# A change to a kernel

A Trainium2 kernel in raw Bass. Each change is traced through the code before it is run; then its result is given, and at the end why.

## The inputs

From the reference program:

~~~python
D_MODEL = 2048
BATCH = 1
SEQ = 512
DEPTH = 2
N_META = 16
N_MIXERS = 2
EPS = 1e-6
A_INNER = 2 * D_MODEL
A_HEADS = 8
A_HEAD_IN = A_INNER // A_HEADS
A_DV = A_HEAD_IN
A_DQK = A_HEAD_IN // 2
A_CONV = 4
A_CHUNK = 64
B_HEAD_DIM = 128
B_HEADS = D_MODEL // B_HEAD_DIM
B_INNER = B_HEADS * B_HEAD_DIM
B_QBLOCK = 128
N_A = (DEPTH + 1) // 2
N_B = DEPTH // 2
kernel_name = 'hybrid_mlstm_fox_meta'
_drawn_inputs = setup_inputs
def setup_inputs(seed: int = 0) -> dict:
    key = jax.random.key(seed)
    ks = jax.random.split(key, 24)
    nrm = jax.random.normal
    f32 = jnp.float32
    x = nrm(ks[0], (BATCH, SEQ, D_MODEL), f32)
    meta_tokens = nrm(ks[1], (N_META, D_MODEL), f32)
    a_norm = 1.0 + 0.02 * nrm(ks[2], (N_A, D_MODEL), f32)
    a_w_in = nrm(ks[3], (N_A, D_MODEL, 3 * A_INNER), f32) * D_MODEL ** -0.5
    a_conv_w = nrm(ks[4], (N_A, A_CONV, A_INNER), f32) * A_CONV ** -0.5
    a_conv_b = 0.02 * nrm(ks[5], (N_A, A_INNER), f32)
    a_w_q = nrm(ks[6], (N_A, A_HEADS, A_HEAD_IN, A_DQK), f32) * A_HEAD_IN ** -0.5
    a_w_k = nrm(ks[7], (N_A, A_HEADS, A_HEAD_IN, A_DQK), f32) * A_HEAD_IN ** -0.5
    a_w_v = nrm(ks[8], (N_A, A_HEADS, A_HEAD_IN, A_DV), f32) * A_HEAD_IN ** -0.5
    gate_in = 2 * A_HEADS * A_DQK + A_HEADS * A_DV
    a_w_gate = nrm(ks[9], (N_A, gate_in, 2 * A_HEADS), f32) * gate_in ** -0.5
    b_in = 0.1 * nrm(ks[10], (N_A, A_HEADS), f32)
    b_fg = jnp.linspace(3.0, 6.0, A_HEADS, dtype=f32)[None, :] + 0.1 * nrm(ks[11], (N_A, A_HEADS), f32)
    a_b_gate = jnp.concatenate([b_in, b_fg], axis=-1)
    a_head_norm = 1.0 + 0.02 * nrm(ks[12], (N_A, A_INNER), f32)
    a_skip = 1.0 + 0.02 * nrm(ks[13], (N_A, A_INNER), f32)
    a_w_out = nrm(ks[14], (N_A, A_INNER, D_MODEL), f32) * A_INNER ** -0.5
    b_norm = 1.0 + 0.02 * nrm(ks[15], (N_B, D_MODEL), f32)
    b_w_in = nrm(ks[16], (N_B, D_MODEL, 4 * B_INNER + B_HEADS), f32) * D_MODEL ** -0.5
    b_b_f = 3.0 + 0.5 * nrm(ks[17], (N_B, B_HEADS), f32)
    b_q_norm = 1.0 + 0.02 * nrm(ks[18], (N_B, B_HEAD_DIM), f32)
    b_k_norm = 1.0 + 0.02 * nrm(ks[19], (N_B, B_HEAD_DIM), f32)
    b_w_out = nrm(ks[20], (N_B, B_INNER, D_MODEL), f32) * B_INNER ** -0.5
    final_norm = 1.0 + 0.02 * nrm(ks[21], (D_MODEL,), f32)
    return {'x': x, 'meta_tokens': meta_tokens,
            'a_norm': a_norm, 'a_w_in': a_w_in, 'a_conv_w': a_conv_w, 'a_conv_b': a_conv_b,
            'a_w_q': a_w_q, 'a_w_k': a_w_k, 'a_w_v': a_w_v, 'a_w_gate': a_w_gate, 'a_b_gate': a_b_gate,
            'a_head_norm': a_head_norm, 'a_skip': a_skip, 'a_w_out': a_w_out,
            'b_norm': b_norm, 'b_w_in': b_w_in, 'b_b_f': b_b_f, 'b_q_norm': b_q_norm,
            'b_k_norm': b_k_norm, 'b_w_out': b_w_out, 'final_norm': final_norm}
def setup_inputs(seed=0):
    import zlib
    import numpy as np
    out = dict(_drawn_inputs(seed))
    spreads = {}
    factors = {'a_conv_b': 3.274,
     'a_head_norm': 5.773,
     'a_skip': 8.0,
     'b_norm': 8.0,
     'b_q_norm': 8.0,
     'b_k_norm': 8.0,
     'final_norm': 2.764}
    for name, (base, spread) in spreads.items():
        noise = np.random.default_rng([zlib.crc32(name.encode()), seed]).standard_normal(out[name].shape)
        drawn = base * np.exp(spread * noise) if base else spread * noise
        out[name] = __import__('jax').numpy.asarray(drawn.astype(out[name].dtype))
    for name, factor in factors.items():
        out[name] = (out[name] * factor).astype(out[name].dtype)
    return out
~~~

## The kernel

This version passes the check below. Parts that the changes do not touch are left out, as marked.

~~~python
from contextlib import ExitStack
import concourse.bass as bass
from concourse import mybir
F32 = mybir.dt.float32
F32R = mybir.dt.float32r
ALU = mybir.AluOpType
ACT = mybir.ActivationFunctionType
AX_X = mybir.AxisListType.X
ds = bass.ds
P = 128
BANK = 512
def hybrid_trunk(nc, x, meta_tokens, a_norm, a_w_in, a_conv_w, a_conv_b, a_w_q, a_w_k, a_w_v,
                 a_w_gate, a_b_gate, a_head_norm, a_skip, a_w_out, b_norm, b_w_in, b_b_f,
                 b_q_norm, b_k_norm, b_w_out, final_norm, out):
    _, SEQ, D = x.shape
    META = meta_tokens.shape[0]
    T = META + SEQ
    HT = T // 2
    HS = SEQ // 2
    KT = D // P
    AI = a_w_in.shape[2] // 3
    AH, DV, DQK = a_w_q.shape[1], a_w_q.shape[2], a_w_q.shape[3]
    CT = DV // P
    QT = DQK // P
    NG = a_w_gate.shape[2]
    BH, BD = b_b_f.shape[1], b_q_norm.shape[1]
    TAPS = a_conv_w.shape[1]
    EPS = 1e-6
    S_TILES = [(0, META)] + [(META + P * i, P) for i in range(SEQ // P)]
    NS = len(S_TILES)
    NT = SEQ // P
    E_OFF = [sum(T - s for s, _ in S_TILES[:j]) for j in range(NS + 1)]
# ... lines 33 to 35 left out
    A3_0 = A2_0 + AH * A2_PER
    B1_0 = A3_0 + 2 * KT
    B2_0 = B1_0 + 1 + BH * B1_PER
# ... lines 39 to 45 left out
    FT = AI // P
    C_CW, C_CB = 0, TAPS * FT
# ... lines 48 to 53 left out
    with ExitStack() as ctx:
        def sb(name, shape, dt=F32, scope=ctx):
            return scope.enter_context(nc.sbuf_tensor(name, shape, dt))
        def sem(name):
            return ctx.enter_context(nc.semaphore(name))
# ... lines 59 to 64 left out
        y_d = dram("y_scratch", [P, FT * T])
# ... lines 66 to 68 left out
        XH = sb("xh", [P, KT, T], F32R)
        XL = sb("xl", [P, KT, T], F32R)
# ... lines 71 to 74 left out
        ones = sb("ones", [P, P])
        causal01 = sb("causal01", [P, P])
        par = sb("par", [P, NPAR])
        rstd = sb("rstd", [P, T])
        rtmp = sb("rtmp", [P, T])
        eps_t = sb("eps", [P, 1])
        sq = [sb(f"sq{i}", [P, T]) for i in range(2)]
# ... lines 82 to 84 left out
        hT0 = sb("h0", [P, KT, T], scope=s0)
        x_nat = sb("x_nat", [P, NT, D], scope=s0)
        meta_nat = sb("meta_nat", [META, D], scope=s0)
# ... lines 88 to 101 left out
        wg = sb("wg", [P, 2 * QT + CT, NG], scope=s1)
        gacc = sb("gacc", [NG, T], scope=s1)
        bg = sb("bg", [NG, 1], scope=s1)
        s1.close()
# ... lines 106 to 116 stand in the diff
        th2 = [sb(f"th2{i}", [P, T], scope=s2) for i in range(2)]
        mix = sb("mix", [P, T], scope=s2)
        gate2 = sb("gate2", [P, T], scope=s2)
        yb = [sb(f"yb{i}", [P, T], scope=s2) for i in range(2)]
        aT = sb("aT", [P, NS, AH], scope=s2)
        s2.close()
        s2g = ExitStack()
        gr = {n: sb(f"gr_{n}", [AH, T], scope=s2g)
# ... lines 125 to 132 stand in the diff
        Y = sb("y", [P, BH, SEQ], scope=s4)
        QR = sb("q_raw", [P, SEQ], scope=s4)
# ... lines 135 to 146 left out
        th4 = sb("th4", [P, SEQ], scope=s4)
# ... lines 148 to 154 left out
        hT5 = sb("h5", [P, KT, T], scope=s5)
        o_nat = [sb(f"o_nat{i}", [P, BANK], scope=s5) for i in range(2)]
        s5.close()
        mm = [ctx.enter_context(nc.psum_tensor(f"mm{i}", [P, 2 * BANK], F32)) for i in range(2)]
        ax = [ctx.enter_context(nc.psum_tensor(f"ax{i}", [P, 2 * BANK], F32)) for i in range(2)]
        def halves(ps, n=HT, rows=P):
            return ps[0:rows, :].rearrange("p (a n) -> p a n", a=2)[:, :, 0:n]
# ... lines 162 to 167 stand in the diff
        (x_loaded, par_loaded, const_ready, ident0, par_tr, par_ready, x_tr, h_copied, h_stored, h_loaded,
         sq_ready, sumsq_done, ln_ready, rstd_ready, xt_ready, xh_ready, xl_ready) = (sem(n) for n in (
            "x_loaded", "par_loaded", "const_ready", "ident0", "par_tr", "par_ready", "x_tr", "h_copied",
# ... lines 171 to 186 left out
        y_stored = [sem(f"y_stored{i}") for i in range(2)]
        y_loaded, h_acc, h_stored2, h_loaded2 = (sem(n) for n in ("y_loaded", "h_acc", "h_stored2", "h_loaded2"))
# ... lines 189 to 200 left out
        w_q = a_w_q[0].rearrange("h (k p) m -> p (h k) m", p=P)
        w_k = a_w_k[0].rearrange("h (k p) m -> p (h k) m", p=P)
# ... lines 203 to 208 stand in the diff
        @block.sync
        def _(sp):
            def load(b, par_, src, cols=P, tiles=KT, at=0, done=None):
# ... lines 212 to 217 left out
            def load_qkv(h, par_):
                b = qkv_block(h)
                load(b, par_, w_k[:, ds(h * CT, CT), :], DQK, CT, DQK, wk_raw_ready)
                sp.wait_ge(wk_raw_ready, h * 16 + 16)
                load(b, par_, w_q[:, ds(h * CT, CT), :], DQK, CT)
                load(b + 1, 1 - par_, w_v[:, ds(h * CT, CT), :], DV, CT)
                if not (isinstance(h, int) and h == 0):
# ... lines 225 to 230 stand in the diff
            sp.wait_ge(h_stored, 16)
            with sp.Fori(1, AH) as h:
# ... lines 233 to 256 left out
        def _(pool):
# ... lines 258 to 303 left out
            def load_v_floor(h):
                src = v_d[ds(h, 1)].rearrange("a p n -> (a p) n")
# ... lines 306 to 318 left out
            with pool.Fori(0, AH - 1) as h:
                pool.wait_ge(e_arg, h * NS + NS)
                load_negm(h + 1)
                pool.wait_ge(sc_done, h * NS + NS)
                load_qk(h + 1)
                pool.wait_ge(pv_done, h * (1 + CT) + (1 + CT))
# ... lines 325 to 335 stand in the diff
            pool.wait_ge(h_acc, 2 * KT)
            pool.dma_start(h_d, flat(hT3[:, :, :])).then_inc(h_stored2, 16)
# ... lines 338 to 347 left out
        def _(act):
            def round_w(b, par_):
                if isinstance(b, int) and b >= BLOCKS:
                    return
                act.wait_ge(w_raw_ready[par_], b * 8 + (16 - 8 * par_))
                if not (isinstance(b, int) and b < 2):
                    act.wait_ge(blk_done, b - 1)
                act.activation(w_hi[par_][:, :], w_raw[par_][:, :], ACT.Copy).then_inc(w_hi_ready, 1)
            def inv_sqrt(src, dst, scale, tmp, n, view, ln, done):
                act.activation(view(tmp), src, ACT.Ln, bias=eps_t[:, 0:1], scale=scale).then_inc(ln, 1)
                act.wait_ge(ln, n)
                act.activation(dst, tmp, ACT.Exp, scale=-0.5).then_inc(done, 1)
# ... lines 360 to 363 left out
                    (b_q_norm[0], 1, 2, KT), (b_k_norm[0], 1, 2, KT + 1)]
            for src, n, t, at in rows:
# ... lines 366 to 383 stand in the diff
                act.wait_ge(xt_ready, j + 1)
                act.activation(XH[:, j, :], xt0[j % 2][:, :], ACT.Copy).then_inc(xh_ready, 1)
# ... lines 386 to 388 left out
            def conv_tile(h, c, n, npar):
# ... lines 390 to 392 left out
                src = halves(mm[p])
# ... lines 394 to 400 left out
                act.activation(two(conv[p][:, :]), src, ACT.Identity,
                               bias=par[:, ds(h * CT + (C_CB + c), 1)],
                               scale=par[:, ds(h * CT + (C_CW + (TAPS - 1) * FT + c), 1)]).then_inc(cv_aff, 1)
# ... lines 404 to 422 left out
            with act.Fori(1, AH) as h:
                b0 = xm_block(h, 0)
# ... lines 425 to 437 left out
            act.activation(gr["floor"][:, :], gr["m"][:, :], ACT.Exp, scale=-1.0).then_inc(gexp, 1)
# ... lines 439 to 449 stand in the diff
                        act.wait_ge(e_arg, h * NS + NS)
                        act.activation(EW[0:META, 0:T], EW[0:META, 0:T], ACT.Exp).then_inc(e_ready, 1)
                        act.activation(EW[:, T:], EW[:, T:], ACT.Exp).then_inc(e_ready, 1)
                for c in range(CT):
                    act.wait_ge(g_ready, h * (2 * CT) + (CT + c + 1))
                    if c >= 2:
                        act.wait_ge(sumg_done, h * CT + (c - 1))
                    act.activation(sq[c % 2][:, :], G[:, c, :], ACT.Square).then_inc(sqg_ready, 1)
                for c in range(CT):
                    k = CT + c
# ... lines 460 to 475 stand in the diff
            for f in range(2):
                act.wait_ge(y_loaded, 16 * (f + 1))
                act.wait_ge(blk_done, A3_0 + f * KT)
                round_x(y_in, 1 + f)
# ... lines 480 to 493 stand in the diff
            act.wait_ge(f_row, 2)
            act.activation(fg["e"][:, :], fg["abs"][:, :], ACT.Exp, scale=-1.0).then_inc(fexp, 1)
# ... lines 496 to 504 left out
            def head_b1(h, first, attend):
                b = h * B1_PER + (B1_0 + 1)
                q0 = B1_0 + 1
# ... lines 508 to 515 stand in the diff
                        softmax_exp(h - 1, i)
                act.wait_ge(blk_done, b + 2)
                act.activation(two(KR[:, :]), halves(mm[1]), ACT.Copy).then_inc(qkv4_ev, 1)
                act.activation(two(sq[1][:, :]), halves(mm[1]), ACT.Square).then_inc(sq4_ready, 1)
# ... lines 520 to 525 left out
                act.activation(two(VT[:, :]), halves(mm[0]), ACT.Copy).then_inc(qkv4_ev, 1)
                round_w(b + 4, q0 % 2)
# ... lines 528 to 534 stand in the diff
                act.wait_ge(r4_ready, h * 2 + 1)
                inv_sqrt(ax[0][:, 0:SEQ], rq[:, :], 1.0 / BD, rtmp[:, 0:SEQ], h * 2 + 2, lambda t: t, ln4_ready, r4_ready)
                round_w(b + 5, (q0 + 1) % 2)
            head_b1(0, True, False)
            with act.Fori(1, BH) as h:
                head_b1(h, False, True)
            for i in range(NT):
# ... lines 542 to 557 stand in the diff
                    act.wait_ge(out_stored[n % 2], 16 * (n // 2))
                act.activation(o_nat[n % 2][:, :], ax[n % 2][:, 0:BANK], ACT.Copy).then_inc(o_ready, 1)
# ... lines 560 to 564 left out
        def _(dve):
            def low_w(b, par_):
                if isinstance(b, int) and b >= BLOCKS:
                    return
                dve.wait_ge(w_hi_ready, b + 1)
                dve.tensor_tensor(w_lo[par_][:, :], w_raw[par_][:, :], w_hi[par_][:, :].bitcast(F32),
                                  ALU.subtract).then_inc(w_lo_ready, 1)
# ... lines 572 to 578 left out
            def norm_tile(src, j, gain, xt, base):
                if j >= 2:
                    dve.wait_ge(xl_ready, xl_base + j - 1)
                dve.scalar_tensor_tensor(out=xt[j % 2][:, :], in0=src, scalar=gain, in1=rstd[:, :],
                                         op0=ALU.mult, op1=ALU.mult).then_inc(xt_ready, 1)
            def low_x(src, j, n=T):
# ... lines 585 to 590 stand in the diff
                if j < KT:
                    norm_tile(hT0[:, j, :], j, par[:, C_AN + j:C_AN + j + 1], xt0, 0)
# ... lines 593 to 639 left out
            with dve.Fori(1, AH) as h:
                b0 = xm_block(h, 0)
# ... lines 642 to 673 left out
            dve.tensor_tensor(gr["m"][:, :], gr["B"][:, :], gr["M"][:, :], ALU.add).then_inc(grow, 1)
            dve.tensor_scalar(gr["negm"][:, :], gr["M"][:, :], -1.0, None, ALU.mult).then_inc(grow, 1)
            dve.wait_ge(a_tr, 1)
# ... lines 677 to 719 stand in the diff
                    dve.scalar_tensor_tensor(out=G[:, c, :], in0=OT[:, c, :], scalar=1.0, in1=G[:, c, :],
                                             op0=ALU.add, op1=ALU.mult).then_inc(g_ready, 1)
                low_w(b + 6, 0)
                dve.wait_ge(rstd_ready, h + 2)
                dve.wait_ge(xc_loaded, h * 16 + 16)
                for c in range(CT):
# ... lines 726 to 732 left out
                    dve.scalar_tensor_tensor(out=mix[:, :], in0=xcl2[:, c, :],
                                             scalar=par[:, ds(h * CT + (C_SK + c), 1)], in1=mix[:, :],
                                             op0=ALU.mult, op1=ALU.add).then_inc(mix_ready, 1)
                    dve.wait_ge(th2_ready, h * CT + (c + 1))
                    dve.scalar_tensor_tensor(out=two(gate2[:, :]), in0=two(th2[c % 2][:, :]), scalar=1.0,
# ... lines 738 to 747 stand in the diff
                for j in range(KT):
                    low_x(y_in[:, j, :], j)
                dve.wait_ge(h_loaded, 16)
                with dve.Fori(0, KT // 2) as i:
                    for k in range(2):
# ... lines 753 to 756 left out
                        row = hT3[:, ds(i * 2 + k, 1), :].rearrange("p a (b n) -> p (a b) n", b=2)
# ... lines 758 to 784 left out
            def softmax_in(p_, i):
                w = S_TILES[i + 1][0] + P
                ps, at = ((ax[0], 0), (ax[0], BANK), (ax[1], 0), (ax[0], X0))[i]
                src = ps[:, at:at + w]
# ... lines 789 to 808 left out
            def take_pt(p_, i):
                dve.wait_ge(ptr_done, p_ * (NT + 1) + (i + 1))
                if i < NT:
                    w = (i + 1) * P
                    src = ax[1][:, 0:w] if i % 2 else ax[1][:, BANK:BANK + w]
# ... lines 814 to 816 left out
            def head_b1(h, proj, attend, p_):
                b = h * B1_PER + (B1_0 + 1)
                q0 = B1_0 + 1
# ... lines 820 to 837 left out
                if attend:
                    dve.wait_ge(pv4_done, p_ + 1)
                    row = Y[:, ds(p_, 1), :].rearrange("p a n -> p (a n)")
                    dve.scalar_tensor_tensor(out=row, in0=ax[1][:, BANK:BANK + SEQ], scalar=0.5, in1=row,
# ... lines 842 to 849 stand in the diff
                    dve.tensor_copy(vm4[:, :], ax[0][0:META, BANK:BANK + BD]).then_inc(vn4_ev, 1)
                    dve.wait_ge(r4_ready, h * 2 + 1)
                    dve.scalar_tensor_tensor(out=KH[:, :], in0=KR[:, :], scalar=par[:, C_KN:C_KN + 1], in1=rstd[:, :],
                                             op0=ALU.mult, op1=ALU.mult).then_inc(hat_ready, 1)
# ... lines 854 to 863 left out
            for j in range(KT):
                low_x(Y[:, j, :], j, SEQ)
            dve.wait_ge(h_loaded2, 16)
# ... lines 867 to 874 stand in the diff
                for k in range(2):
# ... lines 876 to 880 left out
            for j in range(KT):
                dve.scalar_tensor_tensor(out=hT5[:, j, META:T], in0=hT5[:, j, META:T],
                                         scalar=par[:, C_FN + j:C_FN + j + 1], in1=rstd[:, 0:SEQ],
# ... lines 884 to 908 stand in the diff
                pe.transpose(mm[0][:, t * P:t * P + n], par_rows[0:n, t, :], ident[0:n, 0:n]).then_inc(par_tr, 1)
            pe.wait_ge(x_loaded, 16 * (NT + 1))
# ... lines 911 to 917 stand in the diff
                        t = pe.transpose(ps[:, BANK + i * P:BANK + (i + 1) * P], x_nat[:, i, j * P:(j + 1) * P], ident[:, :])
                    t.then_inc(x_tr, 1)
# ... lines 920 to 935 left out
            def qkv_tiles(h, par_):
# ... lines 937 to 939 left out
                first = isinstance(h, int) and h == 0
# ... lines 941 to 947 left out
                for j in range(NJ):
# ... lines 949 to 955 left out
                    p_ = par_ if j < 2 * QT else 1 - par_
                    col = j % (2 * QT) * P
                    xh, xl = (xch, xcl) if j < 2 * QT else (xmh, xml)
# ... lines 959 to 965 stand in the diff
                        pe.sem_inc(blk_done, 1)
# ... lines 967 to 995 left out
            for i, (s, n) in enumerate(S_TILES):
                t = pe.transpose(ax[0][0:n, i * AH:(i + 1) * AH], gr["a"][:, s:s + n], ident[0:AH, 0:AH])
# ... lines 998 to 1045 stand in the diff
                        pe.wait_ge(ot_ready, h * CT + (c + 3))
                    else:
                        pe.wait_ge(gate2_ready, h * CT + (c - 1))
                    blockmm(b + k, k % 2, mm[k % 2])
                    if c == 0:
# ... lines 1051 to 1072 stand in the diff
                w = S_TILES[i + 1][0] + P
                q = QH[:, i * P:(i + 1) * P]
                if i < 3:
                    at = (ax[0][:, 0:w], ax[0][:, BANK:BANK + w], ax[1][:, 0:w])[i]
# ... lines 1077 to 1092 left out
            def head_b1(h, proj, attend, p_, first=False):
                b = h * B1_PER + (B1_0 + 1)
                q0 = B1_0 + 1
# ... lines 1096 to 1102 stand in the diff
                    pe.wait_ge(ln4_ready, p_ * 2 + 2)
                    for i in range(3):
# ... lines 1105 to 1118 left out
                if attend:
# ... lines 1120 to 1123 left out
                    pe.wait_ge(pt_ev, p_ * (NT + 1) + 2)
                    transpose_p(p_, 3)
# ... lines 1126 to 1132 stand in the diff
                        pe.wait_ge(pt_ev, p_ * (NT + 1) + (NT + 1))
                    pe.matmul(ax[0][:, 0:SEQ], ones[:, :], sq[0][:, 0:SEQ], start=True, stop=True).then_inc(sum4_done, 1)
# ... lines 1135 to 1143 left out
                if proj:
# ... lines 1145 to 1148 left out
                    pe.transpose(ax[0][0:META, BANK:BANK + P], VT[:, 0:META], ident[:, :]).then_inc(vtr4, 1)
            head_b1(0, True, False, 0, True)
            with pe.Fori(1, BH) as h:
# ... lines 1152 to 1162 stand in the diff
                if n >= 2:
                    pe.wait_ge(o_ready, n - 1)
# ... lines 1165 to 1187 left out
~~~

## The check

Each version is built for the chip and then run in the instruction-level simulator with its race detector on. The run must end, and the outputs must be finite and agree with the reference within bounds. A version can fail by a data race, a semaphore race, a deadlock, NaN or inf, wrong values, a read of memory that it has not written, or a refusal by the build. The simulator fills memory that was never written with NaN and refuses most reads of bytes that still belong to an earlier tile.

## Change 1, to the kernel above

~~~diff
--- before.py
+++ after.py
@@ -106,11 +106,11 @@
         s2 = ExitStack()
         qk2 = sb("qk2", [P, 2 * QT, T], scope=s2)
         v2 = sb("v2", [P, NS, DV], scope=s2)
-        xcl2 = sb("xc_load", [P, CT, T], scope=s2)
+        EW = sb("ew", [P, E_OFF[NS]], scope=s2)
         negm_b = sb("negm_b", [P, T], scope=s2)
         floor_b = sb("floor_b", [P, T], scope=s2)
-        EW = sb("ew", [P, E_OFF[NS]], scope=s2)
         OT = sb("ot", [P, CT, T], scope=s2)
+        xcl2 = sb("xc_load", [P, CT, T], scope=s2)
         G = sb("g", [P, CT, T], scope=s2)
         dn = sb("dn", [P, T], scope=s2)
         rd = sb("rd", [P, T], scope=s2)
@@ -125,8 +125,8 @@
               for n in ("ig", "f", "abs", "e", "lf", "B", "a", "M", "negm", "m", "floor", "one")}
         s2g.close()
         s3 = ExitStack()
+        y_in = sb("y_in", [P, KT, T], scope=s3)
         hT3 = sb("h3", [P, KT, T], scope=s3)
-        y_in = sb("y_in", [P, KT, T], scope=s3)
         xt3 = [sb(f"xt3{i}", [P, T], scope=s3) for i in range(2)]
         s3.close()
         s4 = ExitStack()
@@ -162,6 +162,7 @@
         def two(ap):
             return ap.rearrange("p (a n) -> p a n", a=2)
         X0 = BANK - META
+        SCORES_AT = ((ax[0], X0), (ax[1], 0), (ax[1], BANK), (ax[0], 0), (ax[0], BANK))
         w_raw_ready = [sem(f"w_raw_ready{i}") for i in range(2)]
         wk_raw_ready = sem("wk_raw_ready")
         w_hi_ready, w_lo_ready, blk_done = sem("w_hi_ready"), sem("w_lo_ready"), sem("blk_done")
@@ -203,6 +204,9 @@
         w_v = a_w_v[0].rearrange("h (k p) m -> p (h k) m", p=P)
         w_g = a_w_gate[0].rearrange("(r p) g -> p r g", p=P)
         Z_B = 3 * BH * BD + BH
+        def wait(eng, semaphore, value):
+            if not (isinstance(value, int) and value <= 0):
+                eng.wait_ge(semaphore, value)
         def flat(t):
             return t.rearrange("p a b -> p (a b)")
         block = ctx.enter_context(nc.Block())
@@ -225,6 +229,9 @@
                     sp.wait_ge(gate_mm, h)
                 for r, n, at in ((0, QT, 0), (AH * QT, QT, QT), (2 * AH * QT, CT, 2 * QT)):
                     sp.dma_start(wg[:, at:at + n, :], w_g[:, ds(h * n + r, n), :]).then_inc(wg_loaded, 16)
+            sp.dma_start(meta_nat[:, :], meta_tokens).then_inc(x_loaded, 16)
+            for i in range(NT):
+                sp.dma_start(x_nat[:, i, :], x[0, i * P:(i + 1) * P, :]).then_inc(x_loaded, 16)
             for c in range(CT):
                 load_xm(0, c)
             sp.wait_ge(xl_ready, KT)
@@ -325,11 +332,13 @@
                 load_v_floor(h + 1)
                 store_y(h)
                 load_xc(h + 1)
+            for i in range(2):
+                pool.wait_ge(y_stored[i], 16 * AH * CT // 4)
+            pool.wait_ge(g_ready, 2 * CT * AH)
+            pool.dma_start(flat(y_in[:, :, :]), y_d[:, 0:KT * T]).then_inc(y_loaded, 16)
             store_y(AH - 1)
             for i in range(2):
                 pool.wait_ge(y_stored[i], 16 * AH * CT // 2)
-            pool.wait_ge(sumg_done, AH)
-            pool.dma_start(flat(y_in[:, :, :]), y_d[:, 0:KT * T]).then_inc(y_loaded, 16)
             pool.dma_start(flat(hT3[:, :, :]), h_d).then_inc(h_loaded, 16)
             pool.wait_ge(xl_ready, 2 * KT)
             pool.dma_start(flat(y_in[:, :, :]), y_d[:, KT * T:2 * KT * T]).then_inc(y_loaded, 16)
@@ -366,18 +375,14 @@
                 act.dma_start(par_rows[at:at + n, t, :],
                               src.rearrange("(j p) -> j p", p=P)).then_inc(par_loaded, 16)
             act.dma_start(bf[:, :], b_b_f[0].rearrange("(g a) -> g a", a=1)).then_inc(par_loaded, 16)
-            act.dma_start(meta_nat[:, :], meta_tokens).then_inc(x_loaded, 16)
-            for i in range(NT):
-                act.dma_start(x_nat[:, i, :], x[0, i * P:(i + 1) * P, :]).then_inc(x_loaded, 16)
             round_w(0, 0)
             round_w(1, 1)
             act.wait_ge(ident0, 5)
             for j in range(KT):
-                act.wait_ge(x_tr, j + 1)
-                act.activation(hT0[:, j, :], ax[j % 2][:, X0:2 * BANK], ACT.Copy).then_inc(h_copied, 1)
+                act.wait_ge(h_copied, j + 1)
                 if j >= 2:
                     act.wait_ge(sumsq_done, j - 1)
-                act.activation(sq[j % 2][:, :], ax[j % 2][:, X0:2 * BANK], ACT.Square).then_inc(sq_ready, 1)
+                act.activation(sq[j % 2][:, :], hT0[:, j, :], ACT.Square).then_inc(sq_ready, 1)
             act.wait_ge(sumsq_done, KT)
             inv_sqrt(halves(mm[1]), rstd[:, :], 1.0 / D, rtmp[:, :], 1, two, ln_ready, rstd_ready)
             for j in range(KT):
@@ -439,11 +444,11 @@
             act.wait_ge(v_stored, 32 * AH)
             for i in range(2):
                 act.wait_ge(xc_stored[i], 16 * AH * CT // 2)
-            with act.Fori(0, AH) as h:
+            def head_a2(h):
                 b = h * A2_PER + A2_0
                 for c in range(CT):
                     act.wait_ge(blk_done, b + (c + 1))
-                    act.wait_ge(g_ready, h * (2 * CT))
+                    wait(act, g_ready, h * (2 * CT))
                     act.activation(two(OT[:, c, :]), halves(mm[c % 2]), ACT.Tanh, scale=0.5).then_inc(ot_ready, 1)
                     round_w(b + (c + 2), c % 2)
                     if c == 0:
@@ -460,16 +465,19 @@
                     if c == 0:
                         round_w(b + (k + 2), 0)
                         act.wait_ge(sumg_done, h * CT + CT)
-                        act.wait_ge(y_ready, h * CT)
-                        inv_sqrt(halves(ax[1]), rstd[:, :], 0.25 / DV, rtmp[:, :], h + 2, two, ln_ready, rstd_ready)
+                        wait(act, y_ready, h * CT)
+                        inv_sqrt(halves(ax[0]), rstd[:, :], 0.25 / DV, rtmp[:, :], h + 2, two, ln_ready, rstd_ready)
                     act.wait_ge(blk_done, b + (k + 1))
                     if c < 2:
-                        act.wait_ge(gate2_ready, h * CT)
+                        wait(act, gate2_ready, h * CT)
                     else:
                         act.wait_ge(gate2_ready, h * CT + (c - 1))
                     act.activation(two(th2[c % 2][:, :]), halves(mm[k % 2]), ACT.Tanh, scale=0.5).then_inc(th2_ready, 1)
                     if c > 0:
                         round_w(b + (k + 2), c % 2)
+            head_a2(0)
+            with act.Fori(1, AH) as h:
+                head_a2(h)
             def round_x(src, use, n=T):
                 for j in range(KT):
                     act.activation(XH[:, j, 0:n], src[:, j, :], ACT.Copy).then_inc(xh_ready, 1)
@@ -480,14 +488,13 @@
                 with act.Fori(0, KT // 2) as i:
                     for k in range(2):
                         round_w(i * 2 + (A3_0 + f * KT + 2 + k), k)
-            for j in range(KT):
-                if j == 0:
-                    act.wait_ge(h_acc, 2 * KT)
-                if j >= 2:
-                    act.wait_ge(sumsq_done, KT + j - 1)
-                act.activation(sq[j % 2][:, :], hT3[:, j, :], ACT.Square).then_inc(sq_ready, 1)
+                        if f:
+                            act.wait_ge(h_acc, i * 2 + (KT + k + 1))
+                            act.wait_ge(sumsq_done, i * 2 + (KT + k - 1))
+                            row = hT3[:, ds(i * 2 + k, 1), :].rearrange("p a n -> p (a n)")
+                            act.activation(sq[k][:, :], row, ACT.Square).then_inc(sq_ready, 1)
             act.wait_ge(sumsq_done, 2 * KT)
-            inv_sqrt(halves(mm[1]), rstd[:, :], 1.0 / D, rtmp[:, :], AH + 2, two, ln_ready, rstd_ready)
+            inv_sqrt(halves(ax[0]), rstd[:, :], 1.0 / D, rtmp[:, :], AH + 2, two, ln_ready, rstd_ready)
             for j in range(KT):
                 act.wait_ge(xt_ready, KT + j + 1)
                 act.activation(XH[:, j, :], xt3[j % 2][:, :], ACT.Copy).then_inc(xh_ready, 1)
@@ -508,8 +515,8 @@
                 act.wait_ge(blk_done, b + 1)
                 if not first:
                     act.wait_ge(hat_ready, h * 2)
-                act.activation(two(QR[:, :]), halves(mm[0], HS), ACT.Copy).then_inc(qkv4_ev, 1)
-                act.activation(two(sq[0][:, 0:SEQ]), halves(mm[0], HS), ACT.Square).then_inc(sq4_ready, 1)
+                act.activation(QR[:, :], mm[0][:, 0:SEQ], ACT.Copy).then_inc(qkv4_ev, 1)
+                act.activation(sq[0][:, 0:SEQ], mm[0][:, 0:SEQ], ACT.Square).then_inc(sq4_ready, 1)
                 round_w(b + 2, q0 % 2)
                 if attend:
                     for i in range(3):
@@ -528,7 +535,7 @@
                 act.wait_ge(blk_done, b + 4)
                 if not first:
                     act.wait_ge(gate4_ready, h)
-                act.activation(two(th4[:, :]), halves(mm[1], HS), ACT.Tanh, scale=0.5).then_inc(th4_ready, 1)
+                act.activation(th4[:, :], mm[1][:, 0:SEQ], ACT.Tanh, scale=0.5).then_inc(th4_ready, 1)
                 act.wait_ge(sum4_done, h * 2 + 1)
                 inv_sqrt(halves(mm[0]), rstd[:, :], 1.0 / BD, rtmp[:, :], h * 2 + 1, two, ln4_ready, r4_ready)
                 act.wait_ge(sum4_done, h * 2 + 2)
@@ -542,16 +549,20 @@
                 softmax_exp(BH - 1, i)
             act.wait_ge(y4_ready, BH)
             round_x(Y, 4, SEQ)
+            def tile_b2(i, k, more=True):
+                if more:
+                    round_w(i * 2 + (B2_0 + 2 + k), (B2_0 + k) % 2)
+                act.wait_ge(h_acc, i * 2 + (2 * KT + k + 1))
+                act.wait_ge(sumsq_done, i * 2 + (2 * KT + k - 1))
+                row = hT5[:, ds(i * 2 + k, 1), META:T].rearrange("p a n -> p (a n)")
+                act.activation(sq[k][:, 0:SEQ], row, ACT.Square).then_inc(sq_ready, 1)
             with act.Fori(0, KT // 2 - 1) as i:
                 for k in range(2):
-                    round_w(i * 2 + (B2_0 + 2 + k), (B2_0 + k) % 2)
-            act.wait_ge(h_acc, 3 * KT)
-            for j in range(KT):
-                if j >= 2:
-                    act.wait_ge(sumsq_done, 2 * KT + j - 1)
-                act.activation(sq[j % 2][:, 0:SEQ], hT5[:, j, META:T], ACT.Square).then_inc(sq_ready, 1)
+                    tile_b2(i, k)
+            for k in range(2):
+                tile_b2(KT // 2 - 1, k, False)
             act.wait_ge(sumsq_done, 3 * KT)
-            inv_sqrt(halves(mm[1], HS), rstd[:, 0:SEQ], 1.0 / D, rtmp[:, 0:SEQ], AH + 3, two, ln_ready, rstd_ready)
+            inv_sqrt(ax[0][:, 0:SEQ], rstd[:, 0:SEQ], 1.0 / D, rtmp[:, 0:SEQ], AH + 3, lambda t: t, ln_ready, rstd_ready)
             for n in range(NT * KT // CT):
                 act.wait_ge(out_tr, n + 1)
                 if n >= 2:
@@ -585,6 +596,9 @@
                 dve.wait_ge(xh_ready, xl_base + j + 1)
                 dve.tensor_tensor(XL[:, j, 0:n], src, XH[:, j, 0:n].bitcast(F32), ALU.subtract).then_inc(xl_ready, 1)
             xl_base = 0
+            for j in range(KT):
+                dve.wait_ge(x_tr, j + 1)
+                dve.tensor_copy(hT0[:, j, :], ax[j % 2][:, X0:2 * BANK]).then_inc(h_copied, 1)
             dve.wait_ge(rstd_ready, 1)
             dve.wait_ge(h_copied, KT)
             for j in range(KT + 1):
@@ -677,43 +691,42 @@
             dve.tensor_copy(aT[0:META, 0, :], ax[0][0:META, 0:AH]).then_inc(grow, 1)
             dve.tensor_copy(flat(aT[:, 1:NS, :]), ax[0][:, AH:NS * AH]).then_inc(grow, 1)
             dve.wait_ge(grow, 12)
-            with dve.Fori(0, AH) as h:
+            def head_a2(h):
                 b = h * A2_PER + A2_0
                 dve.wait_ge(negm_loaded, h * 16 + 16)
-                dve.wait_ge(pv_done, h * (1 + CT))
+                wait(dve, pv_done, h * (1 + CT))
                 for j, (s, n) in enumerate(S_TILES):
                     dve.tensor_scalar(EW[0:n, E_OFF[j]:E_OFF[j + 1]], negm_b[0:n, s:T],
                                       aT[0:n, j, ds(h, 1)], 0.0, ALU.add, ALU.min).then_inc(e_arg, 1)
                 low_w(b + 2, 0)
-                low_w(b + 3, 1)
                 dve.wait_ge(e_ready, h * 2 + 2)
                 for j, (s, n) in enumerate(S_TILES):
                     dg = EW[0:n, E_OFF[j]:E_OFF[j] + n]
                     dve.tensor_tensor(dg, dg, causal01[0:n, 0:n], ALU.mult).then_inc(e_diag, 1)
                 for j, (s, n) in enumerate(S_TILES):
+                    if j == 3:
+                        low_w(b + 3, 1)
                     dve.wait_ge(sc_done, h * NS + (j + 1))
                     if j == 0:
                         dve.wait_ge(e_diag, h * NS + NS)
-                        src = ax[0][0:n, X0:2 * BANK]
-                    else:
-                        src = ax[j % 2][0:n, BANK:BANK + T - s]
+                    ps, at = SCORES_AT[j]
                     row = EW[0:n, E_OFF[j]:E_OFF[j + 1]]
-                    dve.scalar_tensor_tensor(out=row, in0=src, scalar=float(DQK) ** -0.5, in1=row,
+                    dve.scalar_tensor_tensor(out=row, in0=ps[0:n, at:at + T - s], scalar=float(DQK) ** -0.5, in1=row,
                                              op0=ALU.mult, op1=ALU.mult).then_inc(w_ready, 1)
                 low_w(b + 4, 0)
-                low_w(b + 5, 1)
                 dve.wait_ge(floor_loaded, h * 16 + 16)
                 dve.wait_ge(pv_done, h * (1 + CT) + 1)
-                dve.scalar_tensor_tensor(out=two(dn[:, :]), in0=halves(ax[0]), scalar=-1.0, in1=two(floor_b[:, :]),
+                dve.scalar_tensor_tensor(out=two(dn[:, :]), in0=halves(ax[1]), scalar=-1.0, in1=two(floor_b[:, :]),
                                          op0=ALU.mult, op1=ALU.max).then_inc(dn_ready, 1)
                 dve.wait_ge(dn_ready, h * 2 + 1)
-                dve.tensor_tensor(two(dn[:, :]), halves(ax[0]), two(dn[:, :]), ALU.max).then_inc(dn_ready, 1)
+                dve.tensor_tensor(two(dn[:, :]), halves(ax[1]), two(dn[:, :]), ALU.max).then_inc(dn_ready, 1)
                 dve.wait_ge(dn_ready, h * 2 + 2)
                 dve.reciprocal(rd[:, :], dn[:, :]).then_inc(rd_ready, 1)
+                low_w(b + 5, 1)
                 dve.wait_ge(rd_ready, h + 1)
                 for c in range(CT):
                     dve.wait_ge(pv_done, h * (1 + CT) + (c + 2))
-                    dve.tensor_tensor(two(G[:, c, :]), halves(ax[(c + 1) % 2]), two(rd[:, :]), ALU.mult).then_inc(g_ready, 1)
+                    dve.tensor_tensor(two(G[:, c, :]), halves(ax[c % 2]), two(rd[:, :]), ALU.mult).then_inc(g_ready, 1)
                 dve.wait_ge(ot_ready, h * CT + CT)
                 dve.wait_ge(g_ready, h * (2 * CT) + CT)
                 for c in range(CT):
@@ -738,10 +751,13 @@
                                              in1=halves(mm[k % 2]), op0=ALU.add, op1=ALU.mult).then_inc(gate2_ready, 1)
                     dve.wait_ge(gate2_ready, h * CT + (c + 1))
                     dve.wait_ge(mix_ready, h * (2 * CT) + (2 * c + 2))
-                    dve.wait_ge(y_stored[c % 2], h * (8 * CT) + (c // 2) * 16)
+                    wait(dve, y_stored[c % 2], h * (8 * CT) + (c // 2) * 16)
                     dve.tensor_tensor(yb[c % 2][:, :], mix[:, :], gate2[:, :], ALU.mult).then_inc(y_ready, 1)
                     if c < CT - 1:
                         low_w(b + (k + 3), (k + 3) % 2)
+            head_a2(0)
+            with dve.Fori(1, AH) as h:
+                head_a2(h)
             for f in range(2):
                 xl_base = KT * (1 + f)
                 dve.wait_ge(y_loaded, 16 * (f + 1))
@@ -842,8 +858,8 @@
                                              op0=ALU.mult, op1=ALU.mult).then_inc(y4_ready, 1)
                 if proj:
                     dve.wait_ge(th4_ready, h + 1)
-                    row = Y[:, ds(h, 1), :].rearrange("p a (b n) -> p (a b) n", b=2)
-                    dve.scalar_tensor_tensor(out=row, in0=two(th4[:, :]), scalar=1.0, in1=halves(mm[1], HS),
+                    row = Y[:, ds(h, 1), :].rearrange("p a n -> p (a n)")
+                    dve.scalar_tensor_tensor(out=row, in0=th4[:, :], scalar=1.0, in1=mm[1][:, 0:SEQ],
                                              op0=ALU.add, op1=ALU.mult).then_inc(gate4_ready, 1)
                     dve.wait_ge(vtr4, h * 2 + 2)
                     dve.tensor_copy(flat(vn4[:, :, :]), ax[1][:, 0:NT * BD]).then_inc(vn4_ev, 1)
@@ -867,8 +883,8 @@
             def add_b2(i, k, more=True):
                 b = i * 2 + (B2_0 + k)
                 dve.wait_ge(blk_done, b + 1)
-                row = hT5[:, ds(i * 2 + k, 1), META:T].rearrange("p a (b n) -> p (a b) n", b=2)
-                dve.tensor_tensor(row, row, halves(mm[k], HS), ALU.add).then_inc(h_acc, 1)
+                row = hT5[:, ds(i * 2 + k, 1), META:T].rearrange("p a n -> p (a n)")
+                dve.tensor_tensor(row, row, mm[k][:, 0:SEQ], ALU.add).then_inc(h_acc, 1)
                 if more:
                     low_w(b + 2, (B2_0 + k) % 2)
             with dve.Fori(0, KT // 2 - 1) as i:
@@ -884,25 +900,33 @@
                                          op0=ALU.mult, op1=ALU.mult).then_inc(hn_ready, 1)
         @block.tensor
         def _(pe):
-            def three(ps, wh, wl, xh, xl, t0, n, first, last):
+            ALL = ((0, 0, HT), (BANK, HT, HT))
+            REAL = ((0, META, SEQ),)
+            PACKED = ((0, 0, SEQ),)
+            def three(ps, wh, wl, xh, xl, spans, first, last):
                 for k, (w, v) in enumerate(((wh, xh), (wh, xl), (wl, xh))):
-                    for a in range(2):
-                        i = pe.matmul(ps[:, a * BANK:a * BANK + n], w, v[:, t0 + a * n:t0 + (a + 1) * n],
+                    for at, t0, n in spans:
+                        i = pe.matmul(ps[:, at:at + n], w, v[:, t0:t0 + n],
                                       start=first and k == 0, stop=last and k == 2)
                 return i
-            def blockmm(b, par_, ps, t0=0, n=HT, fresh=None):
+            def blockmm(b, par_, ps, spans=ALL, fresh=None):
                 pe.wait_ge(w_lo_ready, b + 1)
                 for k in range(KT):
                     if fresh is not None:
                         pe.wait_ge(xl_ready, fresh + k + 1)
                     i = three(ps, w_hi[par_][:, k * P:(k + 1) * P], w_lo[par_][:, k * P:(k + 1) * P],
-                              XH[:, k, :], XL[:, k, :], t0, n, k == 0, k == KT - 1)
+                              XH[:, k, :], XL[:, k, :], spans, k == 0, k == KT - 1)
                 i.then_inc(blk_done, 1)
             def full_sum(ps, src, n, first=True, last=True):
                 for a in range(2):
                     i = pe.matmul(ps[:, a * BANK:a * BANK + n], ones[:, :], src[:, a * n:(a + 1) * n],
                                   start=first, stop=last)
                 return i
+            def sum_squares(n, buf, spans, first, last):
+                pe.wait_ge(sq_ready, n + 1)
+                for at, t0, w in spans:
+                    i = pe.matmul(ax[0][:, at:at + w], ones[:, :], sq[buf][:, t0:t0 + w], start=first, stop=last)
+                i.then_inc(sumsq_done, 1)
             pe.wait_ge(const_ready, 3)
             pe.wait_ge(par_loaded, 16 * 10)
             for t, n in enumerate((P, P, NPAR - 2 * P)):
@@ -911,7 +935,7 @@
             for j in range(KT + 1):
                 if j < KT:
                     if j >= 2:
-                        pe.wait_ge(sq_ready, j - 1)
+                        pe.wait_ge(h_copied, j - 1)
                     ps = ax[j % 2]
                     pe.transpose(ps[:, X0:BANK], meta_nat[:, j * P:(j + 1) * P], ident[0:META, 0:META])
                     for i in range(NT):
@@ -959,7 +983,7 @@
                     for k in range(CT):
                         at = k * CT * P + col
                         i = three(ax[j % 2], w_hi[p_][:, at:at + P], w_lo[p_][:, at:at + P],
-                                  xh[:, k, :], xl[:, k, :], 0, HT, k == 0, k == CT - 1)
+                                  xh[:, k, :], xl[:, k, :], ALL, k == 0, k == CT - 1)
                     if j % (2 * QT) == 2 * QT - 1:
                         i.then_inc(qkv_mm, 1)
                         pe.wait_ge(qkv_mm, h * NJ + (j + 1))
@@ -998,48 +1022,54 @@
             t.then_inc(a_tr, 1)
             pe.wait_ge(grow, 12)
             pe.wait_ge(gacc_ready, AH + 1)
-            with pe.Fori(0, AH) as h:
+            def scores_a2(h, j):
+                s, n = S_TILES[j]
+                ps, at0 = SCORES_AT[j]
+                if j == 0:
+                    pe.wait_ge(qk_loaded, h * 16 + 16)
+                    wait(pe, ln_ready, h + 1)
+                    wait(pe, g_ready, h * (2 * CT))
+                if j == 3:
+                    pe.wait_ge(w_ready, h * NS + 1)
+                for at, t0, w in ([(X0, 0, META), (BANK, META, SEQ)] if j == 0 else [(at0, s, T - s)]):
+                    for k in range(QT):
+                        i = pe.matmul(ps[0:n, at:at + w], qk2[:, QT + k, s:s + n],
+                                      qk2[:, k, t0:t0 + w], start=k == 0, stop=k == QT - 1)
+                i.then_inc(sc_done, 1)
+            def over_s(ps, stationary):
+                for j, (s, n) in enumerate(S_TILES):
+                    for a in range(2):
+                        lo, hi = max(s, a * HT), (a + 1) * HT
+                        if lo >= hi:
+                            continue
+                        last = not any(max(s2, a * HT) < hi for s2, _ in S_TILES[j + 1:])
+                        i = pe.matmul(ps[:, a * BANK + lo - a * HT:a * BANK + HT], stationary(j, n),
+                                      EW[0:n, E_OFF[j] + lo - s:E_OFF[j] + hi - s], start=j == 0, stop=last)
+                i.then_inc(pv_done, 1)
+            def head_a2(h):
                 b = h * A2_PER + A2_0
                 for c in range(CT):
                     if c < 2:
-                        pe.wait_ge(gate2_ready, h * CT)
+                        wait(pe, gate2_ready, h * CT + (c - 1))
                     else:
                         pe.wait_ge(ot_ready, h * CT + (c - 1))
                     blockmm(b + c, c % 2, mm[c % 2])
+                    if c == 0:
+                        for j in range(3):
+                            scores_a2(h, j)
                     if c == 1:
-                        pe.wait_ge(qk_loaded, h * 16 + 16)
-                        for j, (s, n) in enumerate(S_TILES):
-                            if j < 2:
-                                pe.wait_ge(rstd_ready, h + 1)
-                                pe.wait_ge(g_ready, h * (2 * CT))
-                            else:
-                                pe.wait_ge(w_ready, h * NS + (j - 1))
-                            ranges = ([(X0, 0, META), (BANK, META, SEQ)] if j == 0 else [(BANK, s, T - s)])
-                            for at, t0, w in ranges:
-                                for k in range(QT):
-                                    i = pe.matmul(ax[j % 2][0:n, at:at + w], qk2[:, QT + k, s:s + n],
-                                                  qk2[:, k, t0:t0 + w], start=k == 0, stop=k == QT - 1)
-                            i.then_inc(sc_done, 1)
-                for c in range(-1, CT):
-                    u = c + 1
-                    if u == 0:
+                        for j in range(3, NS):
+                            scores_a2(h, j)
+                    if c == 2:
                         pe.wait_ge(w_ready, h * NS + NS)
-                        pe.wait_ge(v_loaded, h * 32 + 32)
-                    if u == 2:
+                        over_s(ax[1], lambda j, n: ones[0:n, :])
+                pe.wait_ge(v_loaded, h * 32 + 32)
+                for c in range(CT):
+                    if c == 1:
                         pe.wait_ge(dn_ready, h * 2 + 2)
-                    if u > 2:
-                        pe.wait_ge(g_ready, h * (2 * CT) + (u - 2))
-                    ps = ax[u % 2]
-                    for j, (s, n) in enumerate(S_TILES):
-                        w = ones[0:n, :] if c < 0 else v2[0:n, j, c * P:(c + 1) * P]
-                        for a in range(2):
-                            lo, hi = max(s, a * HT), (a + 1) * HT
-                            if lo >= hi:
-                                continue
-                            last = not any(max(s2, a * HT) < hi for s2, _ in S_TILES[j + 1:])
-                            i = pe.matmul(ps[:, a * BANK + lo - a * HT:a * BANK + HT], w,
-                                          EW[0:n, E_OFF[j] + lo - s:E_OFF[j] + hi - s], start=j == 0, stop=last)
-                    i.then_inc(pv_done, 1)
+                    if c > 1:
+                        pe.wait_ge(g_ready, h * (2 * CT) + (c - 1))
+                    over_s(ax[c % 2], lambda j, n: v2[0:n, j, c * P:(c + 1) * P])
                 for c in range(CT):
                     k = CT + c
                     if c < 2:
@@ -1051,22 +1081,27 @@
                         pe.wait_ge(g_ready, h * (2 * CT) + CT)
                         for c2 in range(CT):
                             pe.wait_ge(sqg_ready, h * CT + (c2 + 1))
-                            full_sum(ax[1], sq[c2 % 2], HT, c2 == 0, c2 == CT - 1).then_inc(sumg_done, 1)
-            def out_blocks(b0, count0, loop, n, fresh):
+                            full_sum(ax[0], sq[c2 % 2], HT, c2 == 0, c2 == CT - 1).then_inc(sumg_done, 1)
+            head_a2(0)
+            with pe.Fori(1, AH) as h:
+                head_a2(h)
+            def out_blocks(b0, acc0, spans, fresh, sq0=None):
                 for k in range(2):
-                    blockmm(b0 + k, (b0 + k) % 2, mm[k], n=n, fresh=fresh if k == 0 else None)
+                    blockmm(b0 + k, (b0 + k) % 2, mm[k], spans, fresh if k == 0 else None)
+                if sq0 is not None:
+                    sum_squares(sq0, 0, spans, True, False)
                 with pe.Fori(1, KT // 2) as i:
                     for k in range(2):
-                        pe.wait_ge(h_acc, i * 2 + (count0 + k - 1))
-                        blockmm(i * 2 + (b0 + k), (b0 + k) % 2, mm[k], n=n)
+                        pe.wait_ge(h_acc, i * 2 + (acc0 + k - 1))
+                        blockmm(i * 2 + (b0 + k), (b0 + k) % 2, mm[k], spans)
+                        if sq0 is not None:
+                            sum_squares(i * 2 + (sq0 + k - 1), 1 - k, spans, False, False)
+                if sq0 is not None:
+                    sum_squares(sq0 + KT - 1, 1, spans, False, True)
             pe.wait_ge(gate2_ready, AH * CT)
-            out_blocks(A3_0, 0, True, HT, KT)
+            out_blocks(A3_0, 0, ALL, KT)
             pe.wait_ge(h_acc, KT)
-            out_blocks(A3_0 + KT, KT, True, HT, 2 * KT)
-            pe.wait_ge(h_acc, 2 * KT)
-            for j in range(KT):
-                pe.wait_ge(sq_ready, KT + j + 1)
-                full_sum(mm[1], sq[j % 2], HT, j == 0, j == KT - 1).then_inc(sumsq_done, 1)
+            out_blocks(A3_0 + KT, KT, ALL, 2 * KT, KT)
             pe.wait_ge(rstd_ready, AH + 2)
             blockmm(B1_0, B1_0 % 2, mm[1], fresh=3 * KT)
             def scores(p_, i):
@@ -1096,7 +1131,7 @@
                 if proj:
                     if not first:
                         pe.wait_ge(ln4_ready, h * 2 - 1)
-                    blockmm(b, q0 % 2, mm[0], META, HS)
+                    blockmm(b, q0 % 2, mm[0], REAL)
                 if attend:
                     pe.wait_ge(hat_ready, p_ * 2 + 2)
                     pe.wait_ge(vn4_ev, p_ * 2 + 2)
@@ -1126,7 +1161,7 @@
                     transpose_p(p_, NT)
                 if proj:
                     pe.wait_ge(sq4_ready, h * 2 + 2)
-                    blockmm(b + 3, (q0 + 1) % 2, mm[1], META, HS)
+                    blockmm(b + 3, (q0 + 1) % 2, mm[1], REAL)
                     pe.wait_ge(qkv4_ev, h * 3 + 3)
                     full_sum(mm[0], sq[1], HT).then_inc(sum4_done, 1)
                     if attend:
@@ -1152,11 +1187,8 @@
                 head_b1(h, True, True, h - 1)
             head_b1(BH, False, True, BH - 1)
             pe.wait_ge(y4_ready, BH)
-            out_blocks(B2_0, 2 * KT, True, HS, 4 * KT)
-            pe.wait_ge(h_acc, 3 * KT)
-            for j in range(KT):
-                pe.wait_ge(sq_ready, 2 * KT + j + 1)
-                full_sum(mm[1], sq[j % 2], HS, j == 0, j == KT - 1).then_inc(sumsq_done, 1)
+            out_blocks(B2_0, 2 * KT, PACKED, 4 * KT, 2 * KT)
+            pe.wait_ge(ln_ready, AH + 3)
             for n in range(NT * KT // CT):
                 i, jg = n % NT, n // NT
                 pe.wait_ge(hn_ready, (jg + 1) * CT)
~~~

### Trace

1. Hunks in order.
- s2: `EW` takes third place, `xcl2` moves behind `OT`. s3: `y_in` before `hT3`.
- `SCORES_AT`: five PSUM places in `ax[0]`, `ax[1]`. `wait` skips constant values <= 0.
- `x_loaded` DMAs move from act to sp.
- pool: the first `y_in` load moves ahead of `store_y(AH - 1)`; the `sumg_done` wait goes.
- `hT0` copy moves to dve; act squares `hT0`.
- `head_a2` is peeled on act, dve, pe; the group sum moves to `ax[0]`.
- A3 and B2 squares are interleaved, summed in `ax[0]` (`sq_ready`, `sumsq_done`, `h_acc`).
- B1's q and z blocks and B2 use one 512-wide span.
- pe: scores, denominator and PV reordered; new `ln_ready >= AH + 3` wait.

2. Constants: T=528, HT=264, KT=16, CT=4, QT=2, NS=5, AH=8, X0=496. `E_OFF[5]` = 528+512+384+256+128 = 1808. The head uses blocks b..b+7, and `h * 8 + A2_0` keeps parity.

3. Layout, assuming closed scopes start at one base (bytes per partition). s2: `qk2` 0–8448, `v2` –18688, `EW` –25920, `negm_b` –28032, `floor_b` –30144, `OT` –38592, `xcl2` –47040, `G` –55488, then `dn`, `rd`, `th2`, `mix`, `gate2`, `yb`, `aT`. s3: `y_in` 0–33792, `hT3` –67584. Totals are unchanged.
Does the early `y_in` load overwrite live data? It covers `qk2` to the front of `OT`. It waits `g_ready >= 64`, the last `OT`-reading dve op of head 7. That dve stream had waited `pv_done` for the last PV (covers `v2`, `EW`, `qk2` readers on pe) and `ot_ready`. `floor_b` and `negm_b` readers precede it on dve, behind `dn_ready` and `e_ready`. Closed.
Source: columns 0..16·T are heads 0–3. `y_stored[i] >= 128` is 8 stores each; the loop has issued heads 0–6, 14 stores each. Can the value 128 be met ambiguously? dve waits `y_stored[c % 2]` before rewriting `yb[c % 2]`, so one DMA per semaphore is in flight and 128 means eight complete. The body of `store_y` is left out.

4. `hT3` load: covers the rest of `OT` through `yb[0]`, after `y_stored >= 256`, which follows every `y_ready`. The act squares of `G` are ordered by `sqg_ready` → `sumg_done` → `rstd_ready` → dve, so the removed `sumg_done` wait is implied. Second `y_in` load waits `xl_ready >= 32`, which follows the first load. `y_loaded` stays unambiguous.

5. `gr` rows alias the front of s2; `EW` now starts at 18688 instead of 30912-plus. `gr` has 12 rows × 2112 = 25344 bytes, so `EW` newly overlaps rows 8 (tail) to 11: `negm` 16896–19008, `m`, `floor` 21120–23232, `one`. Is dve's first `EW` write ordered after the stores of `negm` and `floor`? It waits `negm_loaded >= 16` and `grow >= 12`. In the passing layout `v2` and `xcl2` (18688–27136) covered those rows by pool loads, so pool must wait for those stores before its head-0 loads. Whether `load_negm(0)` stands behind the `floor` store's completion is in lines left out.

6. Opening. pe j≥2 waits `h_copied >= j-1` before reusing `ax[j % 2]`; dve is now the only reader. act waits `h_copied >= j+1` and `sumsq_done >= j-1`. dve's copies need only `x_tr`; pe needs `x_loaded >= 80` from sp, whose five loads stand first, with no wait. No cycle. The copy is 528 fp32, PSUM to SBUF, legal.

7. Scores banks. j0: `ax[0]` 496:512 (bank 0) and 512:1024 (bank 1). j1: `ax[1]` 0:512. j2: `ax[1]` 512:896. j3: `ax[0]` 0:256. j4: `ax[0]` 512:640. j3 and j4 wait `w_ready >= 5h+1`, the read of j0; meanwhile dve reads j1, j2 in `ax[1]`. dve's read of j3 (bank 0) overlaps only the j4 write (bank 1). j0 waits `ln_ready >= h+1`: the Ln of head h-1 has count h+1 and is the last reader of `ax[0]`; `g_ready >= 8h` covers the `ax[1]` readers. For h=0, `grow >= 12` covers the `aT` copies.

8. Cycle test, head h. pe: block b, scores 0–2, block b+1, wait `w_ready`. dve: `e_arg`, `low_w(b+2)` needs `round_w(b+2)`, needing `blk_done >= b+1`: met. act then does the Exp, `e_ready`; dve does j0–2. `low_w(b+3)` needs block b+1 done, met before pe's wait. Block b+2 needs `ot_ready >= 4h+1` and `w_lo`: met. Denominator waits `w_ready >= 5h+5`, writes `ax[1]`. `low_w(b+4)` needs block b+2; then `dn`, then `low_w(b+5)` needs block b+3, which needs only `w_lo >= b+4`. Order of `w_lo_ready` stays b+2..b+5. `pv_done`: denominator 5h+1, PV c 5h+c+2, matching dve. PV0 writes `ax[0]`, free since `w_ready`; PV1 waits `dn_ready`; PV2 waits G0; the group sum waits `g_ready >= 8h+4`. Relaxed wait `gate2_ready >= 4h-1` for c=0: `mm[0]` last held block k=6 (c=2), gate count 4(h-1)+3. Exact.

9. A3 squares, f=1, tile j=2i+k: act waits `h_acc >= 17+j`, `sumsq_done >= 15+j`; tile j's sum has count 17+j, so tile j-2 is 15+j. pe: blocks 0, 1, sum(16), then block 2 (`h_acc >= 17`), sum n=17 buf 1, block 3, sum n=18 buf 0; last in loop n=30 buf 0, tail n=31 buf 1. Cycle? act order: `round_w(b0+2)`, square 0, `round_w(b0+3)`, square 1. dve: add 0, `low_w(b0+2)`, add 1. Square 1 needs `h_acc >= 18`, after block 1. All met. At j=0, `sumsq_done >= 15` is long met; `sq[0]` readers of head 7 are behind act's `sumg_done` wait. `ax[0]` last read by Ln AH+1, ordered through `rstd_ready`, `gate2_ready`. The removed `h_acc >= 32` wait is implied by `sq_ready >= 32`.

10. B1/B2 spans. `REAL` writes 0:512 from columns 16:528, one bank, 512 columns; readers match. `PACKED` reads `XH` 0:512, written by `round_x(Y, 4, SEQ)`. B2 counts: tile j waits `h_acc >= 33+j`, `sumsq_done >= 31+j`. At j=0 `sq[0]` was last read by the `sum4` matmul, which act awaited; j=1 likewise for `sq[1]`. First `sum_squares` writes `ax[0]` after `y4_ready >= BH`, behind the softmax readers. The output transposes into `ax[n % 2]` wait `ln_ready >= 11`, the final Ln. Closed. act's square of `hT5` row j follows add j; dve's later scaling follows `rstd_ready`, a wait left out.

11. Register operands: `wait` with register h passes values ≥ 0 for h ≥ 1. `ds(h, 1)` with integer 0 appears in the peeled B1 head already; no space grows.

12. Weighing. No printed line shows a certain fault; counts, banks and cycles close. The open point is step 5, `EW` over the `gr` rows `negm` and `floor`, decided by unseen pool lines; a fault there would be a data race. The riskiest new printed access is the early `y_in` load over `OT`, closed by `pool.wait_ge(g_ready, 2 * CT * AH)`. The forecast is a pass, with a race as the main risk.

Verdict before the run: it passes the check (chance of passing: 62 in 100).

### Result

The version passed the check.

## Why change 1 passed

A near version failed with a data race:

~~~text
PsumBankConflict: PSUM bank conflict (core 0): DVE READ(ax0) and the earlier Activation READ(ax0) both use PSUM bank 4, partitions 0-31, and nothing orders them: the earlier instruction is Activation instruction #13 and engine DVE is only synchronized with Activation instructions through #12.
Prior Instruction I-611 : ACT Activation wait:S[x_tr]>=1 out=[dt.float32@sq0_set:[[528, 128], [1, 528]]] in=[dt.float32@ax0_set+496:[[1024, 128], [1, 528]], 0, 1, 0] func=ActivationFunctionType.Square  update:S[sq_ready]++1
[cut]
~~~

From that version to this one:

~~~diff
--- before.py
+++ after.py
@@ -380,8 +380,8 @@
             act.wait_ge(ident0, 5)
             for j in range(KT):
-                act.wait_ge(x_tr, j + 1)
+                act.wait_ge(h_copied, j + 1)
                 if j >= 2:
                     act.wait_ge(sumsq_done, j - 1)
-                act.activation(sq[j % 2][:, :], ax[j % 2][:, X0:2 * BANK], ACT.Square).then_inc(sq_ready, 1)
+                act.activation(sq[j % 2][:, :], hT0[:, j, :], ACT.Square).then_inc(sq_ready, 1)
             act.wait_ge(sumsq_done, KT)
             inv_sqrt(halves(mm[1]), rstd[:, :], 1.0 / D, rtmp[:, :], 1, two, ln_ready, rstd_ready)
@@ -936,5 +936,4 @@
                 if j < KT:
                     if j >= 2:
-                        pe.wait_ge(sq_ready, j - 1)
                         pe.wait_ge(h_copied, j - 1)
                     ps = ax[j % 2]
~~~

The opening loop was the fragile place. The change gives the `hT0` copy to dve, which reads `ax[j % 2][:, X0:2 * BANK]`. In the old kernel the copy and the Square both ran on act, so one engine read those banks.

The near version moved the copy but left the Square on PSUM. At j=0 both engines waited only on `x_tr >= 1`. The message names that pair: I-611, the Square reading 528 columns from `ax0_set+496`, and a DVE read of `ax0`, unordered in bank 4, partitions 0-31.

The rule stands in the message and in the Trainium skill, "PSUM — Partial Sum Buffer": two engines may not touch one bank and quadrant at once, even when both only read. On trn2 that raises a collision error and readers mostly get wrong data. The two sources agree.

This version holds because of `act.wait_ge(h_copied, j + 1)` and `act.activation(sq[j % 2][:, :], hT0[:, j, :], ACT.Square)`. The Square reads SBUF after the copy is complete, and dve alone reads those banks in this loop. With that, `pe.wait_ge(h_copied, j - 1)` suffices before pe rewrites `ax[j % 2]`, and the near version's `pe.wait_ge(sq_ready, j - 1)` can go. Behaviour on the chip: not run.

The trace in hindsight. The forecast was right. Step 6 decided it: "dve is now the only reader", with the `h_copied` waits on act and pe. It did not state the read-against-read bank rule, and step 12 ranked the early `y_in` load as riskier.

Step 5 is inexact in "starts at 18688 instead of 30912-plus": `EW` began at 18688 + 8448 + 2112 + 2112 = 31360. Step 4 is false in "through `yb[0]`": on step 3's layout `gate2` takes 66048–68160 and `yb[0]` starts at 68160, so `hT3`, ending at 67584, stops inside `gate2`; the waits it names cover that smaller range. Step 8 is false in "needs only `w_lo >= b+4`": block b+3 also waits `ot_ready >= 4h+2`, which act gives after block b+1, so no cycle follows. Step 11, in "appears in the peeled B1 head already", leans on passing code, and dve's call of that head is in left-out lines.

Steps 3 to 5 assumed a shared base; steps 3, 5 and 10 rested on left-out lines. The pass settles step 5's doubt about `EW` over `gr` for the simulator.

To carry over. When a PSUM evacuation moves from one engine to another, list every other reader of those banks: two engines reading one bank and quadrant need something that orders them, such as a semaphore, or the second reader can take the SBUF copy after waiting until the copy is complete.
